# A change to a kernel

A Trainium2 kernel in raw Bass. Each change is traced through the code before it is run; then its result is given, and at the end why.

## The inputs

From the reference program:

~~~python
D_MODEL = 1024
BATCH = 1
SEQ = 512
DEPTH = 1
DEC_BATCH = 8
DEC_SEQ = 8
PAST_LEN = 4096
PAGE_SIZE = 128
D_INNER = 2 * D_MODEL
SSD_HEAD_DIM = 64
SSD_HEADS = D_INNER // SSD_HEAD_DIM
SSD_GROUPS = 4
HEADS_PER_GROUP = SSD_HEADS // SSD_GROUPS
D_STATE = 128
D_CONV = 4
CONV_DIM = D_INNER + 2 * SSD_GROUPS * D_STATE
SSD_CHUNK = 128
MLA_HEADS = 8
Q_LORA = D_MODEL // 4
KV_LORA = D_MODEL // 4
QK_NOPE = 128
ROPE_DIM = 64
V_HEAD = 128
ROPE_THETA = 10000.0
ATTN_SCALE = (QK_NOPE + ROPE_DIM) ** -0.5
Q_BLOCK = 128
N_EXPERTS = 32
TOP_K = 4
D_FF = D_MODEL
SWIGLU_ALPHA = 1.702
SWIGLU_LIMIT = 7.0
MOE_BLOCK = 128
DN_ALPHA = (2 * DEPTH) ** 0.25
DN_BETA = (8 * DEPTH) ** -0.25
LN_EPS = 1e-5
RMS_EPS = 1e-6
IN_SIZES = (Q_LORA, KV_LORA, ROPE_DIM, D_INNER, CONV_DIM, SSD_HEADS, D_MODEL, D_MODEL)
IN_SPLITS = tuple(int(s) for s in np.cumsum(IN_SIZES)[:-1])
D_IN_TOTAL = int(sum(IN_SIZES))
kernel_name = 'hybrid_ssd_mla_moe_deepnorm_step'
~~~

The reference program's inputs, by name, type and shape:

~~~text
x_prompt: float32 [1, 512, 1024]
x_sample: float32 [8, 8, 1024]
cache_kv_latent: float32 [1, 320, 128, 256]
cache_k_rope: float32 [1, 320, 128, 64]
state_ssm: float32 [1, 8, 32, 64, 128]
state_conv: float32 [1, 8, 3, 3072]
page_table: int32 [8, 32]
w_in: float32 [1, 1024, 7776]
ssd_conv_w: float32 [1, 4, 3072]
ssd_conv_b: float32 [1, 3072]
ssd_dt_bias: float32 [1, 32]
ssd_a_log: float32 [1, 32]
ssd_d: float32 [1, 32]
ssd_norm_g: float32 [1, 2048]
mla_q_norm_g: float32 [1, 256]
w_q_b: float32 [1, 256, 1536]
mla_kv_norm_g: float32 [1, 256]
w_kv_b: float32 [1, 256, 2048]
w_branch_a: float32 [1, 2048, 1024]
w_branch_b: float32 [1, 1024, 1024]
w_out: float32 [1, 1024, 1024]
ln1_g: float32 [1, 1024]
ln1_b: float32 [1, 1024]
router_w: float32 [1, 1024, 32]
router_b: float32 [1, 32]
exp_w_gu: float32 [1, 32, 1024, 2048]
exp_b_gu: float32 [1, 32, 2048]
exp_w_down: float32 [1, 32, 1024, 1024]
exp_b_down: float32 [1, 32, 1024]
ln2_g: float32 [1, 1024]
ln2_b: float32 [1, 1024]
~~~

## The kernel

This version passes the check below. Parts that the changes do not touch are left out, as marked.

~~~python
import math
from contextlib import ExitStack, contextmanager
import numpy as np
import concourse.bass as bass
from concourse import mybir
F32 = mybir.dt.float32
F32R = mybir.dt.float32r
I32 = mybir.dt.int32
U32 = mybir.dt.uint32
ALU = mybir.AluOpType
ACT = mybir.ActivationFunctionType
AX = mybir.AxisListType.X
P = 128
D = 1024
SEQ = 512
NSEQ, TS = 8, 8
NS = NSEQ * TS
T = SEQ + NS
NT = 5
ROWS = [P, P, P, P, NS]
# ... lines 21 to 27 left out
DI = 2048
G, HG, PD, NST = 4, 8, 64, 128
SH = G * HG
GW = HG * PD
CONV = DI + 2 * G * NST
KC = 4
NCT = CONV // P
FF = 1024
# ... lines 36 to 42 left out
NEMPTY = E * CAP
# ... lines 44 to 55 left out
K_ID = 0
K_TRI = K_ID + P
K_STRICT = K_TRI + P
K_ONE = K_STRICT + P
K_CAUS = K_ONE + P
K_BTRI = K_CAUS + P
K_BALL = K_BTRI + NS
# ... lines 63 to 120 left out
    both = np.stack([np.cos(ang), np.sin(ang)]).astype(np.float32)
    return np.ascontiguousarray(both.reshape(2, NT, P, half).transpose(2, 0, 1, 3))
@contextmanager
def signals(nc, stage):
    made = []
    def make(name):
        made.append(nc.alloc_semaphore(f"{stage}_{name}"))
        return made[-1]
    yield make
    nc.clear_and_free_semaphores(made)
    nc.all_engine_barrier()
# ... lines 132 to 138 left out
        sem = ctx.enter_context(signals(nc, "latents"))
        buf = lambda n, s: ctx.enter_context(nc.sbuf_tensor(n, s, F32))
# ... lines 141 to 151 left out
        banks = ctx.enter_context(nc.psum_tensor("banks", [P, 8, 512], F32))
# ... lines 153 to 159 left out
        lat_done, norm_turned, norm_out, stored = sem("lat_done"), sem("norm_turned"), sem("norm_out"), sem("stored")
        K = sb.const
# ... lines 162 to 315 left out
AHEAD_UNITS = 3
# ... lines 317 to 319 left out
    at = bass.IndirectOffsetOnAxis(ap=sb.page_rows[:, b, c:c + 1].bitcast(U32), axis=0)
# ... lines 321 to 326 left out
        sem = ctx.enter_context(signals(nc, "prompt_attention"))
        buf = lambda n, s: ctx.enter_context(nc.sbuf_tensor(n, s, F32))
# ... lines 329 to 343 left out
        banks = ctx.enter_context(nc.psum_tensor("banks2", [P, 8, 512], F32))
        K = sb.const
# ... lines 346 to 563 left out
def stage_sample_attention(nc, io, sb):
    NQ = HEADS * TS
    PAIRS = 2 * NSEQ
    UNITS = 2 * PAIRS
    RING = 9
    LENT = (6, 7)
    HALF = 2 * P
    NJ = (KVL + ROPE) // 32
    PARTS = ((0, 4), (4, 8), (8, NJ))
    with ExitStack() as ctx:
        sem = ctx.enter_context(signals(nc, "sample_attention"))
        buf = lambda n, s: ctx.enter_context(nc.sbuf_tensor(n, s, F32))
# ... lines 576 to 579 left out
        own = [s for s in range(AHEAD_UNITS, RING) if s not in LENT]
# ... lines 581 to 605 left out
        banks = ctx.enter_context(nc.psum_tensor("banks3", [P, 8, 512], F32))
        K = sb.const
# ... lines 608 to 618 left out
        with nc.Block() as block:
# ... lines 620 to 647 left out
            def _(pe):
                def fresh():
                    for b in range(NSEQ):
                        at, o = slice(SEQ + TS * b, SEQ + TS * (b + 1)), banks[0:NQ, 7, TS * b:TS * (b + 1)]
# ... lines 652 to 655 left out
                def turn(n):
                    b, half = step(n)
                    pe.wait_ge(expd, n + 1)
                    for g in range(2):
                        if n >= 1:
                            pe.wait_ge(p_out[g], n)
                        for k in range(4):
                            at = (4 * g + k) * P
# ... lines 664 to 670 left out
                def scores(n):
# ... lines 672 to 676 left out
                    for part, (first, end) in enumerate(PARTS):
                        pe.wait_ge(keyed[part], n + 1)
                        for j in range(first, end):
                            for c in range(2):
                                for i in range(4):
                                    at = slice(32 * i, 32 * (i + 1))
# ... lines 683 to 752 left out
            def _(dve):
                def turn_keys(n, part):
                    first, end = PARTS[part]
                    if n >= 1:
                        dve.wait_ge(scored[part], n)
                    for c in range(2):
# ... lines 759 to 761 left out
                        src = rots_of(u) if part == 2 else rows_of(u)[:, :, 32 * first:32 * end]
# ... lines 763 to 845 left out
def stage_merge(nc, io, sb, gate_col, w, x_of, nk, tag):
    with ExitStack() as ctx:
        sem = ctx.enter_context(signals(nc, "merge" + tag))
        buf = lambda n, s, d=F32: ctx.enter_context(nc.sbuf_tensor(n + tag, s, d))
# ... lines 850 to 855 left out
        banks = ctx.enter_context(nc.psum_tensor("banks" + tag, [P, 8, 512], F32))
# ... lines 857 to 865 left out
        with nc.Block() as block:
# ... lines 867 to 933 left out
            def _(dve):
# ... lines 935 to 937 left out
                def tile_low(j):
                    src, hi, lo, k = tiles[j]
# ... lines 940 to 960 left out
def stage_merge_a(nc, io, sb):
    NR, NW = 2, 2
    NM = D // P
    with ExitStack() as ctx:
        sem = ctx.enter_context(signals(nc, "merge_a"))
        buf = lambda n, s, d=F32: ctx.enter_context(nc.sbuf_tensor(n, s, d))
# ... lines 967 to 971 left out
        banks = ctx.enter_context(nc.psum_tensor("banks_a", [P, 8, 512], F32))
# ... lines 973 to 982 left out
        with nc.Block() as block:
            @block.sync
            def _(sp):
                for u in range(NU):
                    p, m = divmod(u, NM)
                    if u >= NR:
                        sp.wait_ge(w_low, u - NR + 1)
                    sp.dma_start(w_raw[:, u % NR], views[p].rearrange("(k p) n -> p k n", p=P)[:, :, m * P:(m + 1) * P]).then_inc(raw_in[u % NR], 16)
# ... lines 991 to 1010 left out
            def _(act):
                def high(u):
                    act.wait_ge(raw_in[u % NR], 16 * (u // NR + 1))
                    if u >= NW:
                        act.wait_ge(w_used, u - NW + 1)
                    act.activation(w_hi[:, u % NW], w_raw[:, u % NR], ACT.Copy).then_inc(w_high, 1)
# ... lines 1017 to 1035 left out
            def _(dve):
                def low(u):
                    dve.wait_ge(w_high, u + 1)
                    dve.tensor_tensor(w_lo[:, u % NW], w_raw[:, u % NR], w_hi[:, u % NW].bitcast(F32), ALU.subtract).then_inc(w_low, 1)
                def tile_low(t):
                    dve.wait_ge(t_high, t + 1)
                    dve.tensor_tensor(lo_of(t), source(t), hi_of(t).bitcast(F32), ALU.subtract).then_inc(t_low, 1)
# ... lines 1043 to 1047 left out
                for u in range(NU):
# ... lines 1049 to 1053 left out
                    if u >= NM:
# ... lines 1055 to 1057 left out
                        if v >= 1:
                            dve.wait_ge(merged, v)
# ... lines 1060 to 1065 stand in the diff
    LP = SEQ + KC - 1
    LS = TS + KC - 1
    with ExitStack() as ctx:
        sem = ctx.enter_context(signals(nc, "conv"))
        buf = lambda n, s: ctx.enter_context(nc.sbuf_tensor(n, s, F32))
        CW = 256
        NC = CONV // CW
# ... lines 1073 to 1091 stand in the diff
        sample = lambda slot: pre[:, slot, LP:].rearrange("p (b t) -> p b t", b=NSEQ)
        with nc.Block() as block:
            @block.sync
            def _(sp):
                for j in range(2):
                    sp.dma_start(w[:, 4 * j:4 * j + 4], w_view[:, 4 * j:4 * j + 4, C_X:C_X + CW]).then_inc(first_in[j], 16)
# ... lines 1098 to 1110 stand in the diff
            @block.tensor
            def _(pe):
                pe.wait_ge(small_in, 48)
# ... lines 1114 to 1119 stand in the diff
                        pe.wait_ge(w_low, c + 1)
                    if m >= 3:
                        pe.wait_ge(copied, m - 2)
                    for k in range(KD):
# ... lines 1124 to 1126 left out
                        for wp, parts in ((w_hi, (x_hi, x_lo)), (w_lo, (x_hi,))):
                            for part in parts:
                                for piece in range(2):
# ... lines 1130 to 1142 stand in the diff
                    act.wait_ge(conved, m + 1)
# ... lines 1144 to 1157 left out
                for m in range(NCT):
                    b, s = 2 * (m % 3), m % 3
                    if m % 2 == 0 and 2 <= m < NCT - 2:
                        high(m // 2 + 1)
                    act.wait_ge(ready, m + 1)
                    if m >= 3:
                        act.wait_ge(kept, m - 2)
                    act.activation(pre[:, s, KC - 1:KC - 1 + H2], banks[:, b, 0:H2], ACT.Copy)
                    act.activation(pre[:, s, KC - 1 + H2:LP], banks[:, b + 1, 0:SEQ - H2], ACT.Copy)
                    act.activation(sample(s)[:, :, KC - 1:LS], banks[:, b + 1, SEQ - H2:H2].rearrange("p (b t) -> p b t", b=NSEQ),
# ... lines 1168 to 1173 stand in the diff
                def low(c):
                    dve.wait_ge(w_high, c + 1)
                    dve.tensor_tensor(w_lo[:, c % 2], w[:], w_hi[:, c % 2].bitcast(F32), ALU.subtract).then_inc(w_low, 1)
                for k in range(KD):
                    dve.wait_ge(x_high, k + 1)
                    dve.tensor_tensor(x_lo[:, k, :], sb.xT[:, k, :], x_hi[:, k, :].bitcast(F32), ALU.subtract).then_inc(x_low, 1)
                for j in range(2):
                    dve.wait_ge(first_high, j + 1)
                    dve.tensor_tensor(w_lo[:, 0, 4 * j:4 * j + 4], w[:, 4 * j:4 * j + 4], w_hi[:, 0, 4 * j:4 * j + 4].bitcast(F32), ALU.subtract).then_inc(first_low, 1)
# ... lines 1183 to 1186 left out
                dve.tensor_copy(smallT[:, 0:PER, :], banks[:, 6, 0:PER * NR].rearrange("p (m r) -> p m r", m=PER))
# ... lines 1188 to 1193 stand in the diff
                        low(m // 2 + 1)
                    if m >= 3:
                        dve.wait_ge(kept, m - 2)
                    dve.tensor_copy(sample(s)[:, :, 0:KC - 1], smallT[:, m, S0:W0].rearrange("p (b k) -> p b k", b=NSEQ)).then_inc(state_put, 1)
                    dve.wait_ge(state_put, m + 1)
                    dve.wait_ge(copied, m + 1)
# ... lines 1200 to 1202 left out
                    for k in range(KC):
# ... lines 1204 to 1209 left out
                        else:
                            dve.wait_ge(tap, m * (KC - 1) + k)
                            dve.scalar_tensor_tensor(out=ap, in0=xp, scalar=wk, in1=ap, op0=ALU.mult, op1=ALU.add)
                            ins = dve.scalar_tensor_tensor(out=as_, in0=xs, scalar=wk, in1=as_, op0=ALU.mult, op1=ALU.add)
# ... lines 1214 to 1239 stand in the diff
        zs = buf("zs", [P, GW])
# ... lines 1241 to 1243 left out
        c_of = t23[:, 0:NSEQ * 32].rearrange("p (b x) -> p b x", b=NSEQ)
# ... lines 1245 to 1258 stand in the diff
            "x_scaled", "of_seq", "z_ready", "z_out", "y_ready", "y_step", "gated", "squared6", "rooted6", "inverse", "normed6"))
        yt_ready, yt_out, st_ready, st_step, st_new = (sem(n) for n in ("yt_ready", "yt_out", "st_ready", "st_step", "st_new"))
# ... lines 1261 to 1267 stand in the diff
        z_view = io.w_in.rearrange("(k p) n -> p k n", p=P)
        tri = lambda i, n: K[0:n, K_TRI:K_TRI + n] if i < 4 else K[0:n, K_BTRI:K_BTRI + n]
# ... lines 1270 to 1277 stand in the diff
                    for q in range(4):
                        at = g * GW + q * P
                        sp.dma_start(h0[:, q], io.ssm[:, at:at + P, :].rearrange("b p n -> p b n")).then_inc(h_in, 16)
                def decays(k):
                    g, i = unit(k)
                    n = ROWS[i]
                    at = i * SH + g * HG
                    sp.dma_start(dec[0:n, k % 3, :, 0:n], io.acs_rows[at:at + HG, 0:n].unsqueeze(0).broadcast_to((n, HG, n))).then_inc(dec_in[k % 3], 16)
                def new_states(g):
                    sp.wait_ge(fin_out, g + 1)
                    sp.dma_start(io.o_ssmp[g * GW:(g + 1) * GW, :].rearrange("(q p) n -> p q n", p=P), st_out[:]).then_inc(p_out, 16)
                    sp.wait_ge(hs_out, 8 * (g + 1))
                    for q in range(4):
                        at = g * GW + q * P
                        sp.dma_start(io.o_ssms[:, at:at + P, :].rearrange("b p n -> p b n"), h0[:, q]).then_inc(h_out, 16)
# ... lines 1293 to 1302 stand in the diff
                old_states(0)
# ... lines 1304 to 1320 left out
                sp.wait_ge(p_out, 16 * G)
# ... lines 1322 to 1329 stand in the diff
                    pool.wait_ge(xs_out, k + 1)
# ... lines 1331 to 1334 left out
                    for o, f in ((xdt, sb.dt[0:n, i]), (xend, w_end[0:n, i]), (xd, d_b[0:n])):
                        ins = pool.tensor_tensor(heads(o[0:n, k % 2], n), x, f[:, g * HG:(g + 1) * HG].unsqueeze(2).broadcast_to((n, HG, PD)), ALU.mult)
                    ins.then_inc(scaled, 1)
                    if i == NT - 1:
                        if g >= 1:
                            pool.wait_ge(st_ready, NT * g)
                        pool.tensor_tensor(c_of.rearrange("p (a b) x -> p a b x", a=2),
                                           sb.xbcT[:, 20 + g, SEQ:T].rearrange("p (a x) -> p a x", a=2).unsqueeze(2).broadcast_to((P, 2, 4, 32)),
                                           K[:, K_BCOL:K_BCOL + NSEQ * NS].rearrange("p (b n) -> p b n", b=NSEQ)[:, 0:4, 0:32].unsqueeze(1).broadcast_to((P, 2, 4, 32)),
                                           ALU.mult)
                        pool.wait_ge(cb_out, k + 1)
                        pool.tensor_tensor(b_of[:], b_t[0:NS, k % 2, :].unsqueeze(1).broadcast_to((NS, 4, NST)),
                                           K[0:NS, K_BMOD:K_BMOD + 4].unsqueeze(2).broadcast_to((NS, 4, NST)), ALU.mult).then_inc(of_seq, 1)
                        pool.wait_ge(e_out, g + 1)
                        for j in range(4):
                            pool.wait_ge(hT_ready, 4 * g + j + 1)
                            for b in (j, j + 4):
                                ins = pool.tensor_tensor(h0[:, :, b, :], h0[:, :, b, :], e_seq[:, :, b:b + 1].broadcast_to((P, 4, NST)), ALU.mult)
# ... lines 1353 to 1370 stand in the diff
                    at = slice(P * i, P * i + n)
# ... lines 1372 to 1375 left out
                    for q in range(4):
                        mm = pe.transpose(banks[0:n, 0, q * P:(q + 1) * P], sb.xbcT[:, 4 * g + q, at], K[:, K_ID:K_ID + P])
# ... lines 1378 to 1382 left out
                    pe.transpose(banks[0:n, 1, 0:P], sb.xbcT[:, 16 + g, at], K[:, K_ID:K_ID + P])
# ... lines 1384 to 1391 left out
                def gate(k):
                    g, i = unit(k)
                    n = ROWS[i]
                    pe.wait_ge(wz_in[g % 2], 16 * (g // 2 + 1))
# ... lines 1396 to 1407 left out
                def outputs(k):
                    g, i = unit(k)
                    n = ROWS[i]
                    at = slice(P * i, P * i + n)
# ... lines 1412 to 1417 left out
                    if i < NT - 1:
# ... lines 1419 to 1421 left out
                        pe.matmul(banks[0:n, 5, :], sb.xbcT[:, 20 + g, at], stT[:], start=True, stop=True).then_inc(y_ready, 1)
# ... lines 1423 to 1478 left out
                for k in range(N + 2):
# ... lines 1480 to 1491 left out
                    if 1 <= k <= N:
# ... lines 1493 to 1512 stand in the diff
                    if k >= 2:
                        act.wait_ge(scaled, k - 1)
                    act.activation(xs_t[0:n, k % 2, :], banks[0:n, 0, :], ACT.Copy).then_inc(xs_out, 1)
                def decay(k):
                    n = ROWS[unit(k)[1]]
                    act.wait_ge(seg_out, k + 1)
                    act.activation(dec[0:n, k % 3, :, 0:n], dec[0:n, k % 3, :, 0:n], ACT.Exp).then_inc(dec_out, 1)
# ... lines 1520 to 1537 left out
                def last_state(g):
# ... lines 1539 to 1541 left out
                    act.activation(st_out[:].rearrange("p q n -> p (q n)"), banks[:, 6, :], ACT.Copy).then_inc(fin_out, 1)
# ... lines 1543 to 1557 left out
                for k in range(N + 2):
# ... lines 1559 to 1582 left out
                    else:
# ... lines 1584 to 1589 left out
                        if 1 <= k <= N:
# ... lines 1591 to 1635 stand in the diff
                        dve.wait_ge(hs_ready, 3 * g + q + 1)
                    else:
# ... lines 1638 to 1641 left out
                def weigh(k):
                    n = ROWS[unit(k)[1]]
                    seg = dec[0:n, k % 3, :, 0:n]
                    dve.wait_ge(dec_out, k + 1)
                    dve.wait_ge(cb_out, k + 1)
                    dve.tensor_tensor(seg, seg, cb[0:n, 0:n].unsqueeze(1).broadcast_to((n, HG, n)), ALU.mult).then_inc(w_out, 1)
                for k in range(N + 1):
                    if k < N:
# ... lines 1650 to 1666 left out
                        for h in range(HG):
                            own = acs[0:n, i, g * HG + h:g * HG + h + 1]
# ... lines 1669 to 1672 left out
                    if k >= 1:
# ... lines 1674 to 1688 left out
                        dve.tensor_tensor(heads(off[0:n], n), heads(banks[0:n, 5, :], n), e_acs[0:n, i, hs].unsqueeze(2).broadcast_to((n, HG, PD)),
# ... lines 1690 to 1699 left out
                        dve.tensor_tensor(y[0:n, j % 2, :], y[0:n, j % 2, :], zs[0:n, :], ALU.mult).then_inc(gated, 1)
# ... lines 1701 to 1707 stand in the diff
                                dve.memset(stT[:], 0.0).then_inc(st_new, 1)
                            dve.wait_ge(aged, 4 * (g + 1))
# ... lines 1710 to 1714 left out
                        dve.reciprocal(ssq[0:n, 1:2], ssq[0:n, 1:2]).then_inc(inverse, 1)
# ... lines 1716 to 1724 left out
def expert_room(sb, w_more):
    room = sb.mergedT[:].rearrange("p k t -> p (k t)")
    slots = [room[:, 2 * D * j:2 * D * (j + 1)].rearrange("p (c n) -> p c n", c=2) for j in range(2)]
    return [w_more[:, j] for j in range(NRAW - 2)] + slots
def weight_slot(io, e, s):
    if s < 8:
        h, q = divmod(s, 4)
        src = io.wgu[bass.ds(e, 1), 2 * P * q:2 * P * (q + 1), h * FF:(h + 1) * FF]
    else:
        src = io.wdn[bass.ds(e, 1), 2 * P * (s - 8):2 * P * (s - 7), :]
    return src.rearrange("a (c p) n -> p c (a n)", p=P)
LISTED = 3
def stage_choose(nc, io, sb):
    with ExitStack() as ctx:
        sem = ctx.enter_context(signals(nc, "choose"))
        buf = lambda n, s, d=F32: ctx.enter_context(nc.sbuf_tensor(n, s, d))
        K = sb.const
        h, w_raw, w_hi, w_lo = sb.h, sb.w_raw, sb.w_hi, sb.w_lo
        room = sb.xT[:].rearrange("p k t -> p (k t)")
# ... lines 1744 to 1757 left out
        flag, pos, over, before = buf("flag", [E, 4]), buf("pos", [E, 4]), buf("over", [E, 2]), buf("before", [E, 2])
# ... lines 1759 to 1766 left out
        banks = ctx.enter_context(nc.psum_tensor("banks7", [P, 8, 512], F32))
        w_in_, first_in = [sem(f"w_in{q}") for q in range(4)], [sem(f"first_in{s}") for s in range(AHEAD)]
        x_in, gb_in, wr_in, b_in, cleared, stored = (sem(n) for n in ("x_in", "gb_in", "wr_in", "b_in", "cleared", "stored"))
# ... lines 1770 to 1782 left out
        with nc.Block() as block:
            @block.sync
            def _(sp):
# ... lines 1786 to 1789 left out
                sp.dma_start(g_b, io.g1.broadcast_to((P, D))).then_inc(gb_in, 16)
# ... lines 1791 to 2125 left out
def stage_experts_combine(nc, io, sb):
    NW = 12
# ... lines 2128 to 2130 left out
    with ExitStack() as ctx:
        sem = ctx.enter_context(signals(nc, "experts"))
        buf = lambda n, s, d=F32: ctx.enter_context(nc.sbuf_tensor(n, s, d))
        K = sb.const
        room = sb.xT[:].rearrange("p k t -> p (k t)")
# ... lines 2136 to 2140 left out
        banks = ctx.enter_context(nc.psum_tensor("banks9", [P, 8, 512], F32))
# ... lines 2142 to 2148 left out
        stat, mean, rooted, inverse, shift, normed, gained, done, stored = (sem(n) for n in (
# ... lines 2150 to 2170 left out
        def items(eng, body, first=0, before_more=None):
# ... lines 2172 to 2192 left out
        with nc.Block() as block:
            @block.sync
            def _(sp):
# ... lines 2196 to 2207 left out
                def next_listed(q):
                    at = sp.value_load(sb.item_slot[0:1, bass.ds(q + 1, 1)], min_val=0, max_val=NEMPTY)
# ... lines 2210 to 2216 left out
                at = sp.value_load(sb.item_slot[0:1, 0:1], min_val=0, max_val=NEMPTY)
# ... lines 2218 to 2400 left out
            def _(dve):
# ... lines 2402 to 2442 left out
                def statistics(i):
# ... lines 2444 to 2453 left out
                    dve.reciprocal(mv[0:n, i, 1:2], mv[0:n, i, 1:2]).then_inc(inverse, 1)
# ... lines 2455 to 2474 left out
def program(nc, io):
    with ExitStack() as ctx:
        buf = lambda n, s: ctx.enter_context(nc.sbuf_tensor(n, s, F32))
        sb = Tensors()
        sb.const, sb.xT, sb.dt = buf("const", [P, K_W]), buf("xT", [P, KD, T]), buf("dt", [P, NT, SH])
        sb.mergedT = buf("mergedT", [P, KD, T])
        with ExitStack() as att:
# ... lines 2482 to 2490 left out
            sb.page_rows = att.enter_context(nc.sbuf_tensor("page_rows", [P, NSEQ, 4], I32))
            with ExitStack() as hold:
                sb.rows_ahead = hold.enter_context(nc.sbuf_tensor("rows_ahead", [P, AHEAD_UNITS, BLK, KVL], F32))
                sb.rots_ahead = hold.enter_context(nc.sbuf_tensor("rots_ahead", [P, AHEAD_UNITS, BLK, ROPE], F32))
                with ExitStack() as own:
                    obuf = lambda n, s: own.enter_context(nc.sbuf_tensor(n, s, F32))
# ... lines 2497 to 2504 left out
            stage_merge(nc, io, sb, C_GB, io.wb, lambda k: sb.oT[:, k, :], HEADS, "_b")
# ... lines 2506 to 2513 stand in the diff
            sb.h = mbuf("h", [P, NT, D])
# ... lines 2515 to 2538 left out
    io = Tensors()
    io.xp = i['x_prompt'][0]
    io.xs = i['x_sample'].rearrange("b t d -> (b t) d")
    io.cache_c = i['cache_kv_latent'][0]
    io.cache_r = i['cache_k_rope'][0]
    io.ssm = i['state_ssm'][0].rearrange("b h p n -> b (h p) n")
    io.conv = i['state_conv'][0].rearrange("b k c -> (b k) c")
    io.pages = i['page_table']
    io.w_in = i['w_in'][0]
    io.conv_w = i['ssd_conv_w'][0]
    io.conv_b = i['ssd_conv_b']
    io.dt_bias = i['ssd_dt_bias']
    io.a_log = i['ssd_a_log']
    io.d_skip = i['ssd_d']
    io.gn = i['ssd_norm_g']
    io.gq = i['mla_q_norm_g']
    io.wq = i['w_q_b'][0]
    io.gkv = i['mla_kv_norm_g']
    io.wkv = i['w_kv_b'][0]
    io.wa = i['w_branch_a'][0]
    io.wb = i['w_branch_b'][0]
    io.wo = i['w_out'][0]
    io.g1 = i['ln1_g']
    io.b1 = i['ln1_b']
    io.wr = i['router_w'][0]
    io.br = i['router_b']
    io.wgu = i['exp_w_gu'][0]
    io.bgu = i['exp_b_gu'][0]
    io.wdn = i['exp_w_down'][0]
    io.bdn = i['exp_b_down'][0]
    io.g2 = i['ln2_g']
    io.b2 = i['ln2_b']
    io.consts = i['consts']
    io.rope = i['rope']
    io.o_yp = outs[0][0]
    io.o_ys = outs[1].rearrange("b t d -> (b t) d")
    io.o_cp = outs[2][0, 0]
    io.o_krp = outs[3][0, 0]
    io.o_ssmp = outs[4][0, 0].rearrange("h p n -> (h p) n")
    io.o_convp = outs[5][0, 0]
    io.o_cs = outs[6][0].rearrange("b t d -> (b t) d")
    io.o_krs = outs[7][0].rearrange("b t d -> (b t) d")
    io.o_ssms = outs[8][0].rearrange("b h p n -> b (h p) n")
    io.o_convs = outs[9][0].rearrange("b k c -> (b k) c")
    io.h_rows = scratch("h_rows", (T + P, D))
    io.slots = scratch("slots", (NEMPTY + P, 2))
    io.q_rows = scratch("q_rows", (NSEQ, 32, (KVL + ROPE) // 32, HEADS * TS))
    io.acs_rows = scratch("acs_rows", (NT * SH, P))
    io.y_sum = scratch("y_sum", (T + P, D))
# ... lines 2588 to 2592 left out
    arrays, ins = {}, {}
# ... lines 2594 to 2597 left out
        ins[name] = nc.dram_tensor(f"in_{name}", a.shape, mybir.dt.from_np(a.dtype), kind="ExternalInput").ap()
# ... lines 2599 to 2602 left out
~~~

## The check

Each version is built for the chip and then run in the instruction-level simulator with its race detector on. The run must end, and the outputs must be finite and agree with the reference within bounds. A version can fail by a data race, a semaphore race, a deadlock, NaN or inf, wrong values, a read of memory that it has not written, or a refusal by the build. The simulator fills memory that was never written with NaN and refuses most reads of bytes that still belong to an earlier tile.

## Change 1, to the kernel above

~~~diff
--- before.py
+++ after.py
@@ -1060,6 +1060,11 @@
                         dve.tensor_tensor(in_two(prod[:]), bank_of(u), in_two(sig[:, m, :]), ALU.mult).then_inc(prod_out, 1)
                         dve.wait_ge(prod_out, v + 1)
                         dve.tensor_tensor(sb.mergedT[:, m, :], sb.mergedT[:, m, :], prod[:], ALU.add).then_inc(merged, 1)
+def scan_buffers(nc, sb, scan):
+    buf = lambda n, s: scan.enter_context(nc.sbuf_tensor(n, s, F32))
+    sb.d_b, sb.a_b, sb.t23 = buf("d_b", [P, SH]), buf("a_b", [P, SH]), buf("t23", [P, 2 * NT * SH])
+    sb.t1, sb.acs, sb.aend, sb.e_acs, sb.w_end, sb.e_end = (buf(n, [P, NT, SH]) for n in ("t1", "acs", "aend", "e_acs", "w_end", "e_end"))
+    sb.room = buf("room", [P, CONV])
 def stage_conv(nc, io, sb):
     NR = NSEQ * (KC - 1) + KC + 1
     NO = (KC - 1) * (1 + NSEQ)
@@ -1073,19 +1078,30 @@
         w = buf("w_x", [P, KD, CW])
         w_hi, w_lo = (ctx.enter_context(nc.sbuf_tensor(n, [P, 2, KD, CW], F32R)) for n in ("wx_hi", "wx_lo"))
         x_hi, x_lo = (ctx.enter_context(nc.sbuf_tensor(n, [P, KD, T], F32R)) for n in ("xc_hi", "xc_lo"))
-        small = buf("small", [NR, CONV])
+        small = sb.room[0:NR, :]
         smallT = buf("smallT", [P, NCT, NR])
         pre = buf("pre", [P, 3, LP + NSEQ * LS])
         acc = buf("acc", [P, 2, T])
         lastT = buf("lastT", [P, NCT, NO])
         last = small[0:NO, :]
+        dt_b, a_b, d_b, t1 = buf("dt_b", [P, SH]), sb.a_b, sb.d_b, sb.t1
+        acs, aend, e_acs, w_end, e_end = sb.acs, sb.aend, sb.e_acs, sb.w_end, sb.e_end
+        t2, t3 = (sb.t23[:, NT * SH * j:NT * SH * (j + 1)].rearrange("p (i h) -> p i h", i=NT) for j in range(2))
+        acsT = sb.t23[:, 0:2 * P].rearrange("p (a n) -> p a n", a=2)
+        dta = w_end
+        vec_in, prep_v, prep_a, fixed, sums_ready, sums_out, rows_out = (sem(n) for n in (
+            "vec_in", "prep_v", "prep_a", "fixed", "sums_ready", "sums_out", "rows_out"))
+        tri = lambda i, n: sb.const[0:n, K_TRI:K_TRI + n] if i < 4 else sb.const[0:n, K_BTRI:K_BTRI + n]
+        all_tiles = lambda t: t[:].unsqueeze(1).broadcast_to((P, NT, SH))
         banks = ctx.enter_context(nc.psum_tensor("banks5", [P, 8, 512], F32))
+        row_banks = (banks[:, 7, 320:448], banks[0:SH, 7, 448:512])
+        LAST = NCT // 4
         small_in, w_in_, first_in = sem("small_in"), sem("w_x_in"), [sem("first_in0"), sem("first_in1")]
         first_high, first_low = sem("first_high"), sem("first_low")
         x_high, x_low, w_high, w_low = sem("x_high"), sem("x_low"), sem("w_high"), sem("w_low")
         small_ready, small_out, zeroed = sem("small_ready"), sem("small_out"), sem("zeroed5")
         ready, copied, state_put, tap, conved, done = (sem(n) for n in ("x_ready", "x_copied", "state_put", "tap", "conved", "silu_done"))
-        last_ready, last_out, stored, kept = sem("last_ready"), sem("last_out"), sem("stored5"), sem("kept")
+        last_ready, last_out, stored, kept = sem("last_ready"), sem("last_out"), sb.last_stored, sem("kept")
         S0, W0, B0 = 0, NSEQ * (KC - 1), NSEQ * (KC - 1) + KC
         PER = 17
         w_view = io.w_in.rearrange("(k p) n -> p k n", p=P)
@@ -1098,13 +1114,20 @@
                 sp.dma_start(small[0:W0, :], io.conv).then_inc(small_in, 16)
                 sp.dma_start(small[W0:B0, :], io.conv_w).then_inc(small_in, 16)
                 sp.dma_start(small[B0:NR, :], io.conv_b).then_inc(small_in, 16)
+                for t, src in ((dt_b, io.dt_bias), (a_b, io.a_log), (d_b, io.d_skip)):
+                    sp.dma_start(t[:], src.broadcast_to((P, SH))).then_inc(vec_in, 16)
                 for c in range(1, NC):
                     sp.wait_ge(w_low, c)
                     sp.dma_start(w[:], w_view[:, :, C_X + c * CW:C_X + (c + 1) * CW]).then_inc(w_in_, 16)
-                sp.wait_ge(last_out, NCT // 4)
-                sp.dma_start(io.o_convp, last[0:KC - 1, :]).then_inc(stored, 16)
-                sp.dma_start(io.o_convs, last[KC - 1:NO, :]).then_inc(stored, 16)
-                sp.wait_ge(stored, 32)
+                sp.wait_ge(rows_out, 1)
+                sp.dma_start(io.acs_rows[0:4 * SH, :], acsT[:, 0, :]).then_inc(sb.rows_in, 16)
+                sp.dma_start(io.acs_rows[4 * SH:5 * SH, 0:NS], acsT[0:SH, 1, 0:NS]).then_inc(sb.rows_in, 16)
+                for first, end in ((0, LAST - 1), (LAST - 1, LAST)):
+                    cols = slice(512 * first, 512 * end)
+                    sp.wait_ge(last_out, end)
+                    sp.dma_start(io.o_convp[:, cols], last[0:KC - 1, cols]).then_inc(stored, 16)
+                    sp.dma_start(io.o_convs[:, cols], last[KC - 1:NO, cols]).then_inc(stored, 16)
+                sp.wait_ge(sb.rows_in, 32)
             @block.gpsimd
             def _(pool):
                 pool.memset(pre[:, :, 0:KC - 1], 0.0).then_inc(zeroed, 1)
@@ -1114,6 +1137,27 @@
                 for m in range(NCT):
                     mm = pe.transpose(banks[:, 6 + m // PER, (m % PER) * NR:(m % PER + 1) * NR], small[:, m * P:(m + 1) * P], sb.const[0:NR, K_ID:K_ID + NR])
                 mm.then_inc(small_ready, 1)
+                def cumulate():
+                    pe.wait_ge(prep_v, 6)
+                    for i in range(NT):
+                        n = ROWS[i]
+                        pe.matmul(banks[0:n, 7, i * SH:(i + 1) * SH], tri(i, n), dta[0:n, i, :], start=True, stop=True)
+                        end = sb.const[0:n, K_ONE:K_ONE + n] if i < 4 else sb.const[0:n, K_BALL:K_BALL + n]
+                        pe.matmul(banks[0:n, 7, (NT + i) * SH:(NT + i + 1) * SH], end, dta[0:n, i, :], start=True, stop=True)
+                    for i in range(NT):
+                        n = ROWS[i]
+                        o = row_banks[0][i * SH:(i + 1) * SH, 0:n] if i < 4 else row_banks[1][:, 0:n]
+                        mm = pe.matmul(o, dta[0:n, i, :], tri(i, n), start=True, stop=True)
+                    mm.then_inc(sums_ready, 1)
+                def last_turn(u):
+                    pe.wait_ge(kept, 4 * u + 4)
+                    if u == 0:
+                        pe.wait_ge(small_out, 1)
+                    else:
+                        pe.wait_ge(last_out, u)
+                    for k in range(4):
+                        mm = pe.transpose(banks[0:NO, 6, k * P:(k + 1) * P], lastT[:, 4 * u + k, :], sb.const[:, K_ID:K_ID + P])
+                    mm.then_inc(last_ready, 1)
                 for m in range(NCT):
                     c, b, at = m // 2, 2 * (m % 3), (m % 2) * P
                     if m >= 1:
@@ -1130,13 +1174,12 @@
                                     mm = pe.matmul(banks[:, b + piece, 0:H2], wp[:, c % 2, k, at:at + P], part[:, k, piece * H2:(piece + 1) * H2],
                                                    start=(k == 0 and wp is w_hi and part is x_hi), stop=(k == KD - 1 and wp is w_lo))
                     mm.then_inc(ready, 1)
-                pe.wait_ge(kept, NCT)
-                for u in range(NCT // 4):
-                    if u == 0:
-                        pe.wait_ge(copied, NCT)
-                    for k in range(4):
-                        mm = pe.transpose(banks[0:NO, u, k * P:(k + 1) * P], lastT[:, 4 * u + k, :], sb.const[:, K_ID:K_ID + P])
-                    mm.then_inc(last_ready, 1)
+                    if m % 4 == 2 and m >= 6:
+                        last_turn(m // 4 - 1)
+                    if m == 12:
+                        pe.wait_ge(small_out, 1)
+                        cumulate()
+                last_turn(LAST - 1)
             @block.scalar
             def _(act):
                 def silu(m):
@@ -1168,6 +1211,23 @@
                                    ACT.Copy).then_inc(copied, 1)
                     if m >= 1:
                         silu(m - 1)
+                    if m == 4:
+                        act.wait_ge(prep_v, 3)
+                        act.activation(t2, t2, ACT.Exp).then_inc(prep_a, 1)
+                        act.wait_ge(vec_in, 48)
+                        act.activation(a_b[:], a_b[:], ACT.Exp).then_inc(prep_a, 1)
+                    elif m == 7:
+                        act.wait_ge(prep_v, 4)
+                        act.activation(t3, acs[:], ACT.Ln).then_inc(prep_a, 1)
+                    elif m == 13:
+                        act.wait_ge(sums_ready, 1)
+                        act.activation(acsT[:, 0, :], row_banks[0], ACT.Copy)
+                        act.activation(acsT[0:SH, 1, 0:NS], row_banks[1], ACT.Copy).then_inc(rows_out, 1)
+                    elif m == 16:
+                        act.wait_ge(prep_v, 8)
+                        act.activation(e_acs[:], acs[:], ACT.Exp)
+                        act.activation(e_end[:], aend[:], ACT.Exp)
+                        act.activation(w_end[:], t1[:], ACT.Exp).then_inc(prep_a, 1)
                 silu(NCT - 1)
             @block.vector
             def _(dve):
@@ -1188,6 +1248,49 @@
                 dve.tensor_copy(smallT[:, PER:NCT, :], banks[:, 7, 0:(NCT - PER) * NR].rearrange("p (m r) -> p m r", m=NCT - PER)).then_inc(small_out, 1)
                 dve.wait_ge(small_out, 1)
                 dve.wait_ge(zeroed, 1)
+                def step_lengths():
+                    dve.wait_ge(vec_in, 48)
+                    dve.tensor_tensor(t1[:], sb.dt[:], all_tiles(dt_b), ALU.add).then_inc(prep_v, 1)
+                    dve.wait_ge(prep_v, 1)
+                    dve.tensor_scalar(t2, t1[:], -1.0, None, ALU.mult).then_inc(prep_v, 1)
+                    dve.wait_ge(prep_v, 2)
+                    dve.tensor_tensor(t2, t2, t1[:], ALU.min).then_inc(prep_v, 1)
+                def log_parts():
+                    dve.wait_ge(prep_a, 2)
+                    dve.tensor_scalar(acs[:], t2, 1.0, None, ALU.add).then_inc(prep_v, 1)
+                    dve.wait_ge(prep_v, 4)
+                    dve.reciprocal(aend[:], acs[:])
+                    dve.scalar_tensor_tensor(out=e_acs[:], in0=acs[:], scalar=-1.0, in1=t2, op0=ALU.add, op1=ALU.subtract)
+                    dve.tensor_scalar(t1[:], t1[:], 0.0, None, ALU.max)
+                    dve.tensor_scalar(a_b[:], a_b[:], -1.0, None, ALU.mult).then_inc(fixed, 1)
+                    dve.wait_ge(fixed, 1)
+                    dve.tensor_tensor(e_acs[:], e_acs[:], aend[:], ALU.mult).then_inc(fixed, 1)
+                def decay_rates():
+                    dve.wait_ge(fixed, 2)
+                    dve.wait_ge(prep_a, 3)
+                    dve.tensor_tensor(t3, t3, e_acs[:], ALU.subtract).then_inc(fixed, 1)
+                    dve.wait_ge(fixed, 3)
+                    dve.tensor_tensor(sb.dt[:], t3, t1[:], ALU.add).then_inc(prep_v, 1)
+                    dve.wait_ge(prep_v, 5)
+                    dve.tensor_tensor(dta[:], sb.dt[:], all_tiles(a_b), ALU.mult).then_inc(prep_v, 1)
+                def sums():
+                    dve.wait_ge(prep_v, 6)
+                    dve.memset(acs[NS:P, NT - 1, :], 0.0)
+                    dve.memset(aend[NS:P, NT - 1, :], 0.0)
+                    dve.wait_ge(sums_ready, 1)
+                    for o, at in ((acs, 0), (aend, NT * SH)):
+                        dve.tensor_copy(o[:, 0:4, :], banks[:, 7, at:at + 4 * SH].rearrange("p (i h) -> p i h", i=4))
+                        ins = dve.tensor_copy(o[0:NS, 4, :], banks[0:NS, 7, at + 4 * SH:at + 5 * SH])
+                    ins.then_inc(sums_out, 1)
+                    dve.wait_ge(sums_out, 1)
+                    dve.tensor_tensor(t1[:], aend[:], acs[:], ALU.subtract).then_inc(prep_v, 2)
+                def ends():
+                    dve.wait_ge(prep_a, 4)
+                    dve.tensor_tensor(w_end[:], w_end[:], sb.dt[:], ALU.mult).then_inc(prep_v, 1)
+                def last_copy(u):
+                    dve.wait_ge(last_ready, u + 1)
+                    dve.tensor_copy(last[:, u * 512:(u + 1) * 512], banks[0:NO, 6, :]).then_inc(last_out, 1)
+                steps = {3: step_lengths, 6: log_parts, 9: decay_rates, 13: sums, 17: ends}
                 for m in range(NCT):
                     s = m % 3
                     if m % 2 == 0 and 2 <= m < NCT - 2:
@@ -1214,26 +1317,26 @@
                             ins.then_inc(conved if k == KC - 1 else tap, 1)
                     dve.tensor_copy(lastT[:, m, 0:KC - 1], pre[:, s, SEQ:LP])
                     dve.tensor_copy(lastT[:, m, KC - 1:NO].rearrange("p (b k) -> p b k", b=NSEQ), sample(s)[:, :, TS:LS]).then_inc(kept, 1)
-                for u in range(NCT // 4):
-                    dve.wait_ge(last_ready, u + 1)
-                    dve.tensor_copy(last[:, u * 512:(u + 1) * 512], banks[0:NO, u, :]).then_inc(last_out, 1)
+                    if m in steps:
+                        steps[m]()
+                    if m % 4 == 3 and m >= 7:
+                        last_copy(m // 4 - 1)
+                last_copy(LAST - 1)
 def stage_ssd(nc, io, sb):
     with ExitStack() as ctx:
         sem = ctx.enter_context(signals(nc, "ssd"))
         buf = lambda n, s: ctx.enter_context(nc.sbuf_tensor(n, s, F32))
         K = sb.const
-        dt_b, a_b, d_b = buf("dt_b", [P, SH]), buf("a_b", [P, SH]), buf("d_b", [P, SH])
+        d_b, t1, t23 = sb.d_b, sb.t1, sb.t23
+        acs, e_acs, w_end, e_end = sb.acs, sb.e_acs, sb.w_end, sb.e_end
         gn = buf("gn", [P, 2, GW])
-        t1, t23 = buf("t1", [P, NT, SH]), buf("t23", [P, 2 * NT * SH])
-        t2, t3 = (t23[:, NT * SH * j:NT * SH * (j + 1)].rearrange("p (i h) -> p i h", i=NT) for j in range(2))
-        dta, acs, aend, e_acs, w_end, e_end = (buf(n, [P, NT, SH]) for n in ("dta", "acs", "aend", "e_acs", "w_end", "e_end"))
         wz = buf("wz", [P, 2, KD, GW])
         h0 = buf("h0", [P, 4, NSEQ, NST])
         h0T = buf("h0T", [NST, 4, GW])
         xs_t = buf("xs_t", [P, 2, GW])
         b_t = buf("b_t", [P, 2, NST])
         cb = buf("cb", [P, P])
-        dec = buf("dec", [P, 3, HG, P])
+        dec = sb.room[:].rearrange("p (s h n) -> p s h n", s=3, h=HG)
         xdt, xend, xd = buf("xdt", [P, 2, GW]), buf("xend", [P, 2, GW]), buf("xd", [P, 2, GW])
         y = buf("y", [P, 2, GW])
         off = buf("off", [P, GW])
@@ -1245,14 +1348,12 @@
         b_of = buf("b_of", [NS, 4, NST])
         e_seq = t1[:, 0, 0:4 * NSEQ].rearrange("p (q b) -> p q b", q=4)
         st_out = buf("st_out", [P, 4, NST])
-        acsT = st_out[:, 0:2, :]
         banks = ctx.enter_context(nc.psum_tensor("banks6", [P, 8, 512], F32))
         N = G * NT
         NEW_BANK = (2, 5, 5, 2)
         unit = lambda k: divmod(k, NT)
-        vec_in, wz_in = sem("vec_in"), [sem("wz_in0"), sem("wz_in1")]
+        wz_in = [sem("wz_in0"), sem("wz_in1")]
         h_in, h_out, p_out = sem("h_in"), sem("h_stored"), sem("p_stored")
-        prep_v, prep_a, sums_ready, sums_out = sem("prep_v"), sem("prep_a"), sem("sums_ready"), sem("sums_out")
         xs_ready, xs_out, cb_ready, cb_out, seg_out, dec_out, w_out = (sem(n) for n in (
             "xs_ready", "xs_out", "cb_ready", "cb_out", "seg_out", "dec_out", "w_out"))
         scaled, of_seq, z_ready, z_out, y_ready, y_step, gated, squared, rooted, inverse, normed = (sem(n) for n in (
@@ -1261,7 +1362,7 @@
         hT_ready, hT_out, hT_out2, off_part, fin_ready, fin_out, hs_ready, hs_out = (sem(n) for n in (
             "hT_ready", "hT_out", "hT_out2", "off_part", "fin_ready", "fin_out", "hs_ready", "hs_out"))
         e_out, y_sum, mean_ready = sem("e_out"), sem("y_sum"), sem("mean_ready")
-        rows_out, rows_in, aged = sem("rows_out"), sem("rows_in"), sem("aged")
+        aged = sem("aged")
         gn_in = [sem("gn_in0"), sem("gn_in1")]
         dec_in = [sem(f"dec_in{j}") for j in range(3)]
         heads = lambda t, n: t.rearrange("p (h d) -> p h d", h=HG)
@@ -1270,8 +1371,6 @@
         with nc.Block() as block:
             @block.sync
             def _(sp):
-                for t, src in ((dt_b, io.dt_bias), (a_b, io.a_log), (d_b, io.d_skip)):
-                    sp.dma_start(t[:], src.broadcast_to((P, SH))).then_inc(vec_in, 16)
                 def z_weights(g):
                     sp.dma_start(wz[:, g % 2], z_view[:, :, C_Z + g * GW:C_Z + (g + 1) * GW]).then_inc(wz_in[g % 2], 16)
                 def old_states(g):
@@ -1293,10 +1392,7 @@
                 def norm_gains(g):
                     sp.dma_start(gn[:, g % 2], io.gn[:, g * GW:(g + 1) * GW].broadcast_to((P, GW))).then_inc(gn_in[g % 2], 16)
                 z_weights(0)
-                sp.wait_ge(rows_out, 1)
-                sp.dma_start(io.acs_rows[0:4 * SH, :], acsT[:, 0, :]).then_inc(rows_in, 16)
-                sp.dma_start(io.acs_rows[4 * SH:5 * SH, 0:NS], acsT[0:SH, 1, 0:NS]).then_inc(rows_in, 16)
-                sp.wait_ge(rows_in, 32)
+                sp.wait_ge(sb.last_stored, 64)
                 for k in range(3):
                     decays(k)
                 z_weights(1)
@@ -1322,8 +1418,6 @@
                 sp.wait_ge(h_out, 64 * G)
             @block.gpsimd
             def _(pool):
-                pool.wait_ge(prep_v, 9)
-                pool.wait_ge(vec_in, 48)
                 for k in range(N):
                     g, i = unit(k)
                     n = ROWS[i]
@@ -1353,18 +1447,6 @@
                             ins.then_inc(aged, 1)
             @block.tensor
             def _(pe):
-                pe.wait_ge(prep_v, 6)
-                for i in range(NT):
-                    n = ROWS[i]
-                    pe.matmul(banks[0:n, 0, i * SH:(i + 1) * SH], tri(i, n), dta[0:n, i, :], start=True, stop=True)
-                    last = K[0:n, K_ONE:K_ONE + n] if i < 4 else K[0:n, K_BALL:K_BALL + n]
-                    mm = pe.matmul(banks[0:n, 1, i * SH:(i + 1) * SH], last, dta[0:n, i, :], start=True, stop=True)
-                for i in range(NT):
-                    n = ROWS[i]
-                    o = banks[i * SH:(i + 1) * SH, 2, 0:n] if i < 4 else banks[0:SH, 3, 0:n]
-                    mm = pe.matmul(o, dta[0:n, i, :], tri(i, n), start=True, stop=True)
-                mm.then_inc(sums_ready, 1)
-                pe.wait_ge(sums_out, 1)
                 def inputs(k):
                     g, i = unit(k)
                     n = ROWS[i]
@@ -1493,20 +1575,6 @@
                         outputs(k - 1)
             @block.scalar
             def _(act):
-                act.wait_ge(prep_v, 3)
-                act.activation(t2[:], t2[:], ACT.Exp).then_inc(prep_a, 1)
-                act.wait_ge(vec_in, 48)
-                act.activation(a_b[:], a_b[:], ACT.Exp).then_inc(prep_a, 1)
-                act.wait_ge(prep_v, 4)
-                act.activation(t3[:], acs[:], ACT.Ln).then_inc(prep_a, 1)
-                act.wait_ge(sums_ready, 1)
-                act.activation(acsT[:, 0, :], banks[:, 2, 0:P], ACT.Copy)
-                act.activation(acsT[0:SH, 1, 0:NS], banks[0:SH, 3, 0:NS], ACT.Copy).then_inc(rows_out, 1)
-                act.wait_ge(sums_out, 1)
-                act.activation(e_acs[:], acs[:], ACT.Exp)
-                act.activation(e_end[:], aend[:], ACT.Exp).then_inc(prep_a, 1)
-                act.wait_ge(prep_v, 8)
-                act.activation(w_end[:], w_end[:], ACT.Exp).then_inc(prep_a, 1)
                 def copy_x(k):
                     n = ROWS[unit(k)[1]]
                     act.wait_ge(xs_ready, k + 1)
@@ -1591,45 +1659,7 @@
                             root(k - 1)
             @block.vector
             def _(dve):
-                all_tiles = lambda t: t[:].unsqueeze(1).broadcast_to((P, NT, SH))
-                dve.wait_ge(vec_in, 48)
-                dve.tensor_tensor(t1[:], sb.dt[:], all_tiles(dt_b), ALU.add).then_inc(prep_v, 1)
-                dve.wait_ge(prep_v, 1)
-                dve.tensor_scalar(t2[:], t1[:], -1.0, None, ALU.mult).then_inc(prep_v, 1)
-                dve.wait_ge(prep_v, 2)
-                dve.tensor_tensor(t2[:], t2[:], t1[:], ALU.min).then_inc(prep_v, 1)
-                dve.wait_ge(prep_a, 2)
-                dve.tensor_scalar(acs[:], t2[:], 1.0, None, ALU.add).then_inc(prep_v, 1)
-                dve.wait_ge(prep_v, 4)
-                dve.reciprocal(aend[:], acs[:])
-                dve.scalar_tensor_tensor(out=e_acs[:], in0=acs[:], scalar=-1.0, in1=t2[:], op0=ALU.add, op1=ALU.subtract)
-                dve.tensor_scalar(t1[:], t1[:], 0.0, None, ALU.max)
-                dve.tensor_scalar(a_b[:], a_b[:], -1.0, None, ALU.mult).then_inc(st_step, 1)
-                dve.wait_ge(st_step, 1)
-                dve.tensor_tensor(e_acs[:], e_acs[:], aend[:], ALU.mult).then_inc(st_step, 1)
-                dve.wait_ge(st_step, 2)
-                dve.wait_ge(prep_a, 3)
-                dve.tensor_tensor(t3[:], t3[:], e_acs[:], ALU.subtract).then_inc(st_step, 1)
-                dve.wait_ge(st_step, 3)
-                dve.tensor_tensor(sb.dt[:], t3[:], t1[:], ALU.add).then_inc(prep_v, 1)
-                dve.wait_ge(prep_v, 5)
-                dve.tensor_tensor(dta[:], sb.dt[:], all_tiles(a_b), ALU.mult).then_inc(prep_v, 1)
-                dve.wait_ge(prep_v, 6)
-                dve.memset(acs[NS:P, NT - 1, :], 0.0)
-                dve.memset(aend[NS:P, NT - 1, :], 0.0)
                 dve.memset(stT[:], 0.0).then_inc(st_new, 1)
-                dve.wait_ge(sums_ready, 1)
-                for o, b in ((acs, 0), (aend, 1)):
-                    dve.tensor_copy(o[:, 0:4, :], banks[:, b, 0:4 * SH].rearrange("p (i h) -> p i h", i=4))
-                    ins = dve.tensor_copy(o[0:NS, 4, :], banks[0:NS, b, 4 * SH:5 * SH])
-                ins.then_inc(sums_out, 1)
-                dve.wait_ge(sums_out, 1)
-                dve.wait_ge(prep_a, 3)
-                dve.tensor_tensor(t1[:], aend[:], acs[:], ALU.subtract).then_inc(prep_v, 1)
-                dve.wait_ge(prep_v, 7)
-                dve.tensor_copy(w_end[:], t1[:]).then_inc(prep_v, 1)
-                dve.wait_ge(prep_a, 5)
-                dve.tensor_tensor(w_end[:], w_end[:], sb.dt[:], ALU.mult).then_inc(prep_v, 1)
                 def renew(j, q):
                     g = unit(j)[0]
                     if q < 3:
@@ -1701,7 +1731,7 @@
                         if i < NT - 1:
                             dve.wait_ge(st_ready, j + 1)
                             dve.tensor_tensor(heads(stT[:], P), heads(stT[:], P), e_end[:, i, hs].unsqueeze(2).broadcast_to((P, HG, PD)), ALU.mult).then_inc(st_step, 1)
-                            dve.wait_ge(st_step, 4 + (NT - 1) * g + i)
+                            dve.wait_ge(st_step, 1 + (NT - 1) * g + i)
                             dve.tensor_tensor(stT[:], stT[:], banks[:, 6, :], ALU.add).then_inc(st_new, 1)
                         else:
                             if g + 1 < G:
@@ -2506,8 +2536,12 @@
         with ExitStack() as scan:
             sb.xbcT = scan.enter_context(nc.sbuf_tensor("xbcT", [P, NCT, T], F32))
             sb.yT = sb.xbcT[:, 0:DI // P, :]
-            stage_conv(nc, io, sb)
-            stage_ssd(nc, io, sb)
+            with ExitStack() as own:
+                sem = own.enter_context(signals(nc, "scan"))
+                scan_buffers(nc, sb, own)
+                sb.rows_in, sb.last_stored = sem("rows_in"), sem("last_stored")
+                stage_conv(nc, io, sb)
+                stage_ssd(nc, io, sb)
             stage_merge_a(nc, io, sb)
         with ExitStack() as moe:
             mbuf = lambda n, s, d=F32: moe.enter_context(nc.sbuf_tensor(n, s, d))
~~~

### Trace

1. The diff, hunk by hunk.
- `scan_buffers`: `d_b`, `a_b`, `t23`, `t1`, `acs`, `aend`, `e_acs`, `w_end`, `e_end` and `room` [128, 3072] now live through both stages.
- conv head: `small` becomes `room[0:NR]`; aliases `t2`, `t3`, `acsT` in `t23`, `dta = w_end`; seven new semaphores; `row_banks` in bank 7; `stored = sb.last_stored`.
- conv sync: vector loads, `acs_rows` stores, `last` stores in two parts, final wait only on `rows_in`.
- conv PE: `cumulate` into bank 7 at m == 12; `last_turn` into bank 6.
- conv ACT: steps at m = 4, 7, 13, 16.
- conv DVE: steps at m = 3, 6, 9, 13, 17; `last_copy`.
- ssd: prologue removed on all engines, `dec` aliases `room`, `last_stored` wait, `st_step` constant 4 becomes 1.
- program: a "scan" semaphore scope around both stages.

2. Numbers. CONV = 3072, NCT = 24, NC = 12, LAST = 6, NR = 24 + 4 + 1 = 29, SH = 32, PER = 17. The main loop uses banks `2 * (m % 3)` and the next one, so banks 0 to 5. Bank 7 layout in `cumulate`: acs sums in columns 0:160, end sums in 160:320, `row_banks[0]` in 320:448, `row_banks[1]` in 448:512 on partitions 0:32. The ranges are disjoint and end exactly at 512.

3. Does the reuse of bank 7 or the written-bits spoil the sums? The earlier contents of bank 7 are the small transposes, read by DVE before `small_out`. PE has `pe.wait_ge(small_out, 1)` before `cumulate()`. Every matmul there is `start=True, stop=True`, so clearing the bank's bits only affects accumulation, and nothing accumulates. The Trainium skill, "PSUM — Partial Sum Buffer", states that a first matmul clears bits and leaves the data. Row outputs start at partitions 0, 32, 64, 96. The values are right.

4. Who reads bank 7 after `mm.then_inc(sums_ready, 1)`? There are two readers.
- ACT at m == 13: `act.wait_ge(sums_ready, 1)`, then copies `row_banks[0]` = `banks[:, 7, 320:448]` and `row_banks[1]`.
- DVE at m == 13: `dve.wait_ge(sums_ready, 1)`, then copies `banks[:, 7, 0:128]`, `banks[0:NS, 7, 128:160]`, `banks[:, 7, 160:288]` and `banks[0:NS, 7, 288:320]`.
Both cover quadrants 0 to 3 of bank 7. In the old code ACT read banks 2 and 3 while DVE read banks 0 and 1.

5. Does any chain order the two readers? ACT at m = 13 runs the `pre` copies (`copied` becomes 14), then `silu(12)`, then the bank 7 copies, which signal only `rows_out`. Only SP waits on `rows_out`. DVE at m = 13 waits `copied >= 14`, which comes from the instruction before ACT's bank 7 copies. It then runs the taps, raises `kept` to 14 and enters `sums`, whose waits before the bank 7 copies are `prep_v` and `sums_ready`. So ACT's reads are not ordered before DVE's.
In the other direction, `sums` signals `sums_out` and `prep_v`. ACT waits `prep_v >= 8` only at m == 16. Its waits before the bank 7 copies are `kept >= 11`, `conved >= 13` and `sums_ready`, all raised before `sums`. The `silu` body is partly left out, but it handles tile 12, which DVE finishes before m = 13. The Trainium skill, "PSUM — Partial Sum Buffer", states that a ScalarE read and a VectorE read on one bank and quadrant collide even at disjoint columns. This pair is an unordered bank conflict.

6. Is `t23` safe under the `acsT` overwrite? `acsT` is `t23[:, 0:256]`, overlapping `t2` (0:160) and part of `t3` (160:320). The last DVE reads of `t2` (`log_parts`) and `t3` (`decay_rates`) come before or at the instruction raising `prep_v` to 5. The next instruction waits on 5 and raises 6, PE waits on 6, and ACT waits on `sums_ready`. That chain closes it.

7. `prep_v` and `prep_a` counts. `prep_v`: 1, 2, 3 in `step_lengths`, 4 in `log_parts`, 5 and 6 in `decay_rates`, plus 2 giving 8 in `sums`, 9 in `ends`. `prep_a`: 1 and 2 at m = 4, 3 at m = 7, 4 at m = 16. `fixed`: 1, 2, 3. Each wait matches its producer. On the order of trips, DVE m = 6 needs ACT m = 4, ACT m = 7 needs DVE m = 6, PE m = 12 needs DVE m = 9, ACT m = 16 needs DVE m = 13, and DVE m = 17 needs ACT m = 16. Every dependency points to an earlier trip, so no cycle forms.

8. `dta = w_end`. PE reads `dta` before `sums_ready`. ACT overwrites `w_end` at m = 16, after its own wait on `sums_ready` and on `prep_v >= 8`. ACT's write of `e_acs` follows DVE's last read of it through the same count. In `log_parts`, `reciprocal(aend, acs)` runs while ACT reads `acs` for Ln, and both are SBUF reads. The memsets of `acs[64:128, 4]` follow `prep_a >= 3`, so the Ln read is done. Rows 64:128 of tile 4 are defined before the Exp.

9. Bank 6 and `last`. `last_turn(0)` at m = 6 waits `kept >= 4` and `small_out`. `last_copy(0)` at m = 7 waits `last_ready >= 1`. `last_turn(u)` runs at m = 6, 10, 14, 18, 22 for u = 0 to 4, then u = 5 with `kept >= 24` and `last_out >= 5`. The copies run at m = 7, 11, 15, 19, 23 and after the loop, so `last_out` ends at 6. PE's writes to bank 6 alternate with DVE's reads through `last_out`. `last` overwrites `small`, whose PE reads finish before the bank copies that raise `small_out`. The SP stores wait on 5 for columns 0:2560 and on 6 for columns 2560:3072. The ring holds.

10. Across the stages. Four `stored` DMAs give 64, and ssd waits `last_stored >= 64` before `decays` writes `dec` over `room`. The shape is 3 × 8 × 128 = 3072, which fits. `acs_rows` lands before `sp.wait_ge(sb.rows_in, 32)` in conv. The removed waits (`prep_v 9`, `vec_in 48`, `sums_out`) are replaced by `nc.all_engine_barrier()` at the end of conv's `signals`. Three prologue increments of `st_step` are gone, so 4 becomes 1, and g = 0, i = 0 waits for 1. `prep_v` reaching 9 has no waiter before the clear. What the clear does about a late increment is not printed.

11. Space. Conv gains about 7 KiB of small buffers, and `room` replaces `small` at 12 KiB per partition. In ssd, `room` replaces `dec` at 12 KiB. Several buffer lines are left out, so the total cannot be formed.

12. Weighing. The counts, aliases and cross-stage waits close. The fault found is step 5: ACT and DVE both read PSUM bank 7 after `sums_ready`, with no semaphore between them on any schedule. It is met at m = 13 of the conv stage. The remaining doubt is whether the detector flags a read against a read at disjoint columns, and the skill's rule counts that as a collision. The forecast is a data race through a PSUM bank conflict.

Verdict before the run: it fails with a data race (chance of passing: 33 in 100).

### Result

The version failed with a data race.

~~~text
PsumBankConflict: PSUM bank conflict (core 0): DVE READ(banks5) and the earlier Activation READ(banks5) both use PSUM bank 7, partitions 0-31, and nothing orders them: the earlier instruction is Activation instruction #352 and engine DVE is only synchronized with Activation instructions through #349.
Prior Instruction I-7453 : ACT Activation out=[dt.float32@t23_set+128:[[320, 32], [1, 64]]] in=[dt.float32@banks5_set+4032:[[4096, 32], [1, 64]], 0, 1, 0] func=ActivationFunctionType.Copy  update:S[conv_rows_out]++1
Current Instruction I-7862 : DVE TensorCopy wait:S[conv_sums_ready]>=1 out=[dt.float32@acs_set:[[160, 128], [1, 128]]] in=[dt.float32@banks5_set+3584:[[4096, 128], [1, 128]]] 
~~~

## Trying a fix

Step 5 found this: ACT #352 copies `row_banks[1]` (4032 - 3584 = column 448 of bank 7) while the first `tensor_copy` in DVE's `sums` waits only for `sums_ready`; DVE's knowledge ends at ACT #349. DVE must also wait for `rows_out`, which ACT's last copy raises.

~~~diff
--- before.py
+++ after.py
@@ -1279,4 +1279,5 @@
                     dve.memset(aend[NS:P, NT - 1, :], 0.0)
                     dve.wait_ge(sums_ready, 1)
+                    dve.wait_ge(rows_out, 1)
                     for o, at in ((acs, 0), (aend, NT * SH)):
                         dve.tensor_copy(o[:, 0:4, :], banks[:, 7, at:at + 4 * SH].rearrange("p (i h) -> p i h", i=4))
~~~

Both ACT copies precede the `rows_out` increment, so all four DVE reads of bank 7 follow them. The count is raised once and SP's wait for 1 still holds. No cycle forms: ACT at m == 13 needs `ready` 14, `conved` 13, `kept` 11 and PE's sums, all raised before `sums` begins. No buffer is added. What remains is a second fault hidden behind the first, perhaps in left-out lines. Chance of passing: 86 in 100.

The patched version passed the check.

The passing run confirms the added order, `conv`'s counts and the space total; the patched version was not run on a chip. This cures the fault and keeps the change, giving up the overlap of ACT's and DVE's bank 7 reads. "DVE must also wait" is too strong: ACT waiting for `sums_out` before its copies would order the pair too. The forecast's "No cycle forms" rested on the partly left-out `silu`.

## Why change 1 failed

The rule comes from the Trainium skill, "PSUM — Partial Sum Buffer": two engines on one bank × quadrant collide, read against read and at disjoint columns too. Before the change these copies were also unordered, but ACT read banks 2 and 3 while DVE read banks 0 and 1.

On a chip, overlapping reads would do harm: that page reports status 1004 and mostly wrong data for colliding readers (not run).

The trace in hindsight. Steps 4 and 5 decided it and named the reported pair.

Step 11 is false: "Conv gains about 7 KiB". The gain is 3 × 128 + 1280 + 6 × 640 = 5504 bytes per partition. Step 5's list of ACT's waits omits `act.wait_ge(ready, m + 1)`, 14 at m = 13, raised by PE; it does not order the readers. Step 5 also says that `copied` comes from "the instruction before ACT's bank 7 copies"; `silu(12)` stands between them, which leaves the readers just as unordered.

Step 5 rested on the partly left-out `silu`. Step 10 rested on unprinted behaviour of the clear and barrier.

The message settles step 12's doubt: reads at disjoint columns are flagged. The patched version keeps the unwaited ninth `prep_v` increment and the same buffers, so space suffices and the check accepts the clear. The trace named no second fault, and the run showed none.

To carry over. When a change packs results from separate PSUM banks into one bank, list every engine that reads or writes that bank × quadrant and find what orders each pair of accesses by two different engines, a semaphore chain or a barrier. A shared wait on the producer does not order two readers, and disjoint columns do not keep them from colliding.
